# A change to a kernel

A Trainium2 kernel in raw Bass. Each change is traced through the code before it is run; then its result is given, and at the end why.

## The inputs

From the reference program:

~~~python
D_MODEL = 2048
BATCH = 1
SEQ = 256
DEPTH = 2
HEAD_DIM = 128
N_SLOTS = D_MODEL // HEAD_DIM
N_EVEN = (DEPTH + 1) // 2
N_ODD = DEPTH // 2
NSA_HEADS = 8
NSA_GROUPS = 2
NSA_HPG = NSA_HEADS // NSA_GROUPS
CMP_BLOCK = 32
CMP_STRIDE = 16
CMP_HIDDEN = 256
SEL_BLOCK = 64
SEL_TOP_N = 16
WINDOW = 512
MLA_HEADS = 8
MLA_Q_RANK = 512
MLA_KV_RANK = 256
MLA_NOPE = 128
MLA_ROPE = 64
MLA_V = 128
DSA_HEADS = 16
DSA_KV_HEADS = 4
IDX_HEADS = 16
IDX_DIM = 64
IDX_ROPE = 32
DSA_TOPK_MAX = 256
REL_BUCKETS = 32
REL_MAX_DIST = 128
FFN_HIDDEN = 4096
CONV_WIDTH = 3
ROPE_THETA = 10000.0
EPS = 1e-6
Q_BLOCK = 128
NEG = -1e30
FORCE = 1e9
EVEN_COLS = NSA_HEADS * HEAD_DIM + 6 * NSA_GROUPS * HEAD_DIM + 3 * NSA_HEADS + MLA_Q_RANK + MLA_KV_RANK + MLA_ROPE
EVEN_OUT = NSA_HEADS * HEAD_DIM + MLA_HEADS * MLA_V
ODD_COLS = DSA_HEADS * HEAD_DIM + 2 * DSA_KV_HEADS * HEAD_DIM + IDX_HEADS * IDX_DIM + IDX_DIM + IDX_HEADS
ODD_OUT = DSA_HEADS * HEAD_DIM
~~~

The reference program's inputs, by name, type and shape:

~~~text
x: float32 [1, 256, 2048]
c: float32 [1, 2048]
rel_bias: float32 [32, 16]
ada_w: float32 [2, 2, 2048, 6144]
ada_b: float32 [2, 2, 6144]
norm_g: float32 [2, 2, 2048]
ev_w_in: float32 [1, 2048, 3416]
ev_w_out: float32 [1, 2048, 2048]
nsa_qk_g: float32 [1, 2, 128]
cmp_pe: float32 [1, 2, 32, 128]
cmp_w1: float32 [1, 2, 4096, 256]
cmp_b1: float32 [1, 2, 256]
cmp_w2: float32 [1, 2, 256, 128]
cmp_b2: float32 [1, 2, 128]
mla_q_norm_g: float32 [1, 512]
mla_kv_norm_g: float32 [1, 256]
mla_w_uq: float32 [1, 512, 1536]
mla_w_ukv: float32 [1, 256, 2048]
mla_nope_g: float32 [1, 2, 128]
mla_rope_g: float32 [1, 2, 64]
od_w_in: float32 [1, 2048, 4176]
od_w_out: float32 [1, 2048, 2048]
dsa_qk_g: float32 [1, 2, 128]
ffn_w_up: float32 [2, 2048, 8192]
ffn_conv_w: float32 [2, 3, 8192]
ffn_conv_b: float32 [2, 8192]
ffn_w_down: float32 [2, 4096, 2048]
~~~

## The kernel

This version passes the check below. Parts that the changes do not touch are left out, as marked.

~~~python
import math
from contextlib import ExitStack, contextmanager
import numpy as np
import concourse.bass as bass
from concourse import mybir
F32 = mybir.dt.float32
F32R = mybir.dt.float32r
ALU = mybir.AluOpType
ACT = mybir.ActivationFunctionType
AX_X = mybir.AxisListType.X
P = 128
D = 2048
S = 256
ST = S // P
KT = D // P
HD = 128
NSA_H, NSA_G, MLA_H, DSA_H, DSA_KV = 8, 2, 8, 16, 4
# ... lines 18 to 21 left out
CMP_BLOCK, CMP_STRIDE, CMP_HID = 32, 16, 256
NCMP = S // CMP_STRIDE - 1
# ... lines 24 to 28 left out
E_Q, E_KV, E_GATE = 0, NSA_H * HD, NSA_H * HD + 6 * NSA_G * HD
E_CQ = E_GATE + 3 * NSA_H
E_CKV, E_KPE = E_CQ + Q_RANK, E_CQ + Q_RANK + KV_RANK
E_COLS = E_KPE + ROPE
# ... lines 33 to 38 left out
NB = 512
UK = 2
RING = 4
# ... lines 42 to 49 left out
PE_COL = P
CW_COL = 2 * P
CB_COL = CW_COL + 2 * 3 * 2 * FT
PRM = CB_COL + 2 * 2 * FT
C_ID, C_CAUSAL = 0, P
C_CMASK = C_CAUSAL + S
C_VALID = C_CMASK + ST * NCMP
# ... lines 57 to 65 left out
def constants():
# ... lines 67 to 70 left out
    ends = np.arange(NCMP) * CMP_STRIDE + CMP_BLOCK - 1
    dist = t[:, None] - ends[None, :]
    con[:, C_CMASK:C_VALID] = np.where(dist >= 0, 0.0, NEG).reshape(ST, P, NCMP).transpose(1, 0, 2).reshape(P, -1)
# ... lines 74 to 95 left out
    negrow = np.broadcast_to(np.where(j < S, 0.0, NEG).astype(np.float32), (SLOTS, REV))
# ... lines 97 to 99 left out
        self.handle, self.n = handle, 0
class Lane:
    def __init__(self, eng):
        self.eng, self.last = eng, None
    def done(self, ins, sig):
        ins.then_inc(sig.handle, 1)
        sig.n = sig.n + 1
        self.last = (sig, sig.n)
# ... lines 108 to 142 left out
def trunk_program(nc, x, c, rel_bias, ada_w, ada_b, norm_g, ev_w_in, ev_w_out, nsa_qk_g, cmp_pe, cmp_w1, cmp_b1,
# ... lines 144 to 156 left out
    with ctx:
# ... lines 158 to 171 left out
        with nc.sbuf_tensor("ring", [P, RING, UNIT], F32) as ring:
# ... lines 173 to 175 left out
        prm = sb("prm", [P, PRM])
# ... lines 177 to 183 left out
        st = sb("st", [P, 64])
# ... lines 185 to 187 left out
        cbias = sb("cbias", [P, ST, NCMP, NSA_H])
# ... lines 189 to 210 left out
        ps = ctx.enter_context(nc.psum_tensor("ps", [P, 8, 512], F32))
        toeplitz = nc.dram_tensor("toeplitz", (SLOTS, REV), F32, kind="Internal").ap()
        ident = con[:, C_ID:C_ID + P]
        causal = con[:, C_CAUSAL:C_CAUSAL + S]
        valid = con[:, C_VALID:C_VALID + ST]
        ev = wide[:, 0:ST * E_COLS].rearrange("p (t n) -> p t n", t=ST)
# ... lines 217 to 222 left out
        flat = side[:, 0:2 * CMP_BLOCK * 30].rearrange("p (a l r) -> p a l r", a=2, l=CMP_BLOCK)
# ... lines 224 to 231 left out
        kc = wide[0:NCMP, tail + 768:tail + 1024]
        vc = wide[0:NCMP, tail + 1024:tail + 1280]
        hid = wide[:, tail + 1280:tail + 1400].rearrange("p (a k r) -> p a k r", a=2, k=2)
        kcT = wide[:, tail + 1400:tail + 1400 + NSA_G * NCMP]
# ... lines 236 to 252 left out
        mean_q, mean_k = (st[:, 0:48].rearrange("p (t n) -> p t n", t=ST)[:, :, c0:c1] for c0, c1 in ((0, 16), (16, 24)))
# ... lines 254 to 280 left out
        (ev_sq, ev_var, ev_nrm, gates_raw, gates_ok, ek_T, ek_ok, flat_ok, hid_ok, kc_T, kc_sq, kc_var, kc_ok, kcT_ok,
         vc_ok, mla_out, mla_sq, mla_var, mla_nrm) = (sig(n) for n in (
             "ev_sq", "ev_var", "ev_nrm", "gates_raw", "gates_ok", "ek_T", "ek_ok", "flat_ok", "hid_ok", "kc_T", "kc_sq",
             "kc_var", "kc_ok", "kcT_ok", "vc_ok", "mla_out", "mla_sq", "mla_var", "mla_nrm"))
        (od_sq, od_var, od_nrm, dk_T, dk_ok, irope, iq_T, iq_ok, idx_mm, irel, isum) = (sig(n) for n in (
            "od_sq", "od_var", "od_nrm", "dk_T", "dk_ok", "irope", "iq_T", "iq_ok", "idx_mm", "irel", "isum"))
# ... lines 287 to 293 left out
        def _(sp):
            def row_load(r, at, src):
                n = src.shape[0]
                sp.dma_start(rows[at:at + n, r, :], src).then_inc(rows_in, 16)
# ... lines 298 to 311 left out
            for dst, src in ((con[:, :], k_con), (hot, k_hot), (negrow, k_neg), (tbl, rel_bias),
# ... lines 313 to 315 left out
                sp.dma_start(dst, src).then_inc(params_in, 16)
            sp.dma_start(x_sb[:, :, :], x.rearrange("o (t p) n -> p (o t) n", p=P)).then_inc(x_in, 16)
            def unit(idx, u, src, dst):
                if not (isinstance(idx, int) and idx < RING):
                    sp.wait_ge(unit_used.handle, idx - (RING - 1))
                sp.dma_start(dst, src).then_inc(landed[u % RING], 16)
            def matrix(first, w, units, c0, n, idx_extra=0):
                for u in range(units):
                    g = first + u
                    src = wsrc(w, u * UK, UK, c0, n).rearrange("(k p) n -> p k n", p=P)
                    dst = ring[:, g % RING, 0:UK * n].rearrange("p (k n) -> p k n", k=UK)
                    unit(g + idx_extra, g, src, dst)
# ... lines 328 to 333 left out
            for m, (kind, a, u) in enumerate(MIX + MIX_LATE):
# ... lines 335 to 383 left out
        def _(pool):
            lane = Lane(pool)
            lane.done(nc.gpsimd.memset(ones[:, :], 1.0), ones_ok)
            def clear(n, thirds):
                for t in thirds:
                    lane.done(nc.gpsimd.memset(acc[:, t, :], 0.0), acc_clear)
# ... lines 390 to 393 left out
            def load(m, n, t, k, extra=0):
# ... lines 395 to 400 left out
                src = w[k * P:(k + 1) * P, t * D:(t + 1) * D] if isinstance(k, int) else w[bass.ds(k * P, P), t * D:(t + 1) * D]
                pool.dma_start(slot, src).then_inc(landed_, 16)
# ... lines 403 to 409 left out
            for n in range(4):
# ... lines 411 to 416 left out
                with pool.Fori(0, MOD_PASSES[n]) as i:
                    for j, (t, step, k) in enumerate(MOD_PASS[n]):
                        load(first_mod(n) + j, n, t, i * step + k, i * per)
                for j, (t, k) in enumerate(MOD_REST[n]):
                    load(first_mod(n) + per * MOD_PASSES[n] + j, n, t, k)
        EV_UNITS = []
        for h in range(NSA_H):
# ... lines 424 to 447 left out
        EVA, ODA = Att("ev", EV_UNITS), Att("od", OD_UNITS)
        LAG = 2
        S_B, T_B, O_B, Q_B = 0, 2, 4, 6
        def q_cols(att, n):
# ... lines 452 to 456 left out
            return [ev[:, t, E_Q + h * HD:E_Q + (h + 1) * HD] for t in range(ST)]
        def kv_col(which, g):
            return E_KV + (which * NSA_G + g) * HD
        def pe_attention(pe, lane, att):
            units, qh = att.units, att.qh
            def queries(n):
# ... lines 463 to 469 left out
                if kind == "mla":
                    for t in range(ST):
                        nc.tensor.transpose(ps[0:ROPE, Q_B + 1, t * P:(t + 1) * P],
                                            qf[:, t, h * (HD + ROPE) + HD:(h + 1) * (HD + ROPE)], ident)
                    for t in range(ST):
                        nc.tensor.transpose(ps[:, Q_B, S + t * P:S + (t + 1) * P], kvf[:, t, h * 2 * HD:h * 2 * HD + HD], ident)
                    b = 0
                for t, col in enumerate(q_cols(att, n)):
                    ins = nc.tensor.transpose(ps[:, Q_B + b, t * P:(t + 1) * P], col, ident)
                lane.done(ins, att.q_raw)
            def logits(n):
# ... lines 481 to 486 left out
                if kind == "cmp":
                    g = h // (NSA_H // NSA_G)
                    for t in range(ST):
                        ins = nc.tensor.matmul(ps[:, b, t * P:t * P + NCMP], qs[:, t * P:(t + 1) * P],
                                               kcT[:, g * NCMP:(g + 1) * NCMP], start=True, stop=True)
                else:
                    for t, off, nk in ((1, 0, S), (0, S, P)):
# ... lines 494 to 502 left out
                        for j, (l, r) in enumerate(parts):
                            ins = nc.tensor.matmul(ps[:, b, off:off + nk], l, r, start=j == 0, stop=j == len(parts) - 1)
                lane.done(ins, att.s_ok)
            def output(n):
# ... lines 507 to 512 left out
                if kind == "cmp":
                    for t in range(ST):
                        ins = nc.tensor.transpose(ps[0:NCMP, b, t * P:(t + 1) * P], p[:, t * NCMP:(t + 1) * NCMP], ident)
                else:
                    nc.tensor.transpose(ps[:, b, 0:P], p[:, S:S + P], ident)
                    nc.tensor.transpose(ps[:, b, P:2 * P], p[:, 0:P], ident)
                    ins = nc.tensor.transpose(ps[:, b, 2 * P:3 * P], p[:, P:2 * P], ident)
                lane.done(ins, att.t_ok)
            def values(n):
# ... lines 522 to 529 left out
                if kind == "cmp":
                    ins = nc.tensor.matmul(o, vc[:, g * HD:(g + 1) * HD], PT[0:NCMP, n % 2, 0:S], start=first, stop=last)
                else:
                    v = {"slc": lambda t: ev[:, t, kv_col(3, g):kv_col(3, g) + HD],
                         "win": lambda t: ev[:, t, kv_col(5, g):kv_col(5, g) + HD],
# ... lines 535 to 544 left out
                lane.done(ins, att.o_ok)
# ... lines 546 to 555 left out
        def _(pe):
# ... lines 557 to 561 left out
            for r, (n, at) in enumerate(((ROWS_A, 0), (2 * CMP_BLOCK, PE_COL), (P, CW_COL), (P, CW_COL + P),
                                         (P, CW_COL + 2 * P), (P, CB_COL))):
                ins = nc.tensor.transpose(ps[:, r // 4, (r % 4) * P:(r % 4) * P + n], rows[0:n, r, :], con[0:n, C_ID:C_ID + n])
            lane.done(ins, prm_T)
            ins = nc.tensor.matmul(ps[0:SLOTS, 2, 0:REV], tbl[:, :], hotr, start=True, stop=True)
            lane.done(ins, rev_mm)
            for t in range(ST):
                for j in range(NCMP):
                    d0 = FWD0 + t * P - CMP_STRIDE * j - (CMP_BLOCK - 1)
                    ins = nc.tensor.matmul(ps[:, 3, (t * NCMP + j) * NSA_H:(t * NCMP + j + 1) * NSA_H],
                                           hotf[:, d0:d0 + P], tbl[:, 0:NSA_H], start=True, stop=True)
            lane.done(ins, cb_mm)
# ... lines 574 to 578 left out
            lane.done(ins, flipped)
            pe.wait_ge(bias_ok.handle, 8)
            def modulation(n):
# ... lines 582 to 587 left out
                lane.done(ins, cols_done)
            def normed(n, banks):
                pe.wait_ge(xn_ok.handle, 2 * (n + 1))
                for b in banks:
# ... lines 592 to 595 left out
                    for k in range(2):
                        for t in range(ST):
                            ins = nc.tensor.transpose(ps[:, 4 + b % 4, k * S + t * P:k * S + (t + 1) * P],
                                                      xn[:, t, (2 * b + k) * P:(2 * b + k + 1) * P], ident)
                    lane.done(ins, xT)
            h_parts = ((lambda k: hT_hi[:, k, :]), (lambda k: hT_lo[:, k, :]))
            act_parts = ((lambda k: act_hi[:, k, :]), (lambda k: act_lo[:, k, :]))
            def rows_block(name, first, units, n, bank, left, extra=0, pairs_before=None):
                for u in range(units):
# ... lines 605 to 618 left out
                    lane.done(ins, unit_used)
# ... lines 620 to 630 left out
            def gate_rows(n):
# ... lines 632 to 634 left out
                lane.done(ins, gate_red)
            def out_side(name, n, units, left):
                rows_block(name, 0, units, NB, 0, left, pairs_before=PAIRS_BEFORE[n, "out"])
                if n % 2 == 1:
                    pe.wait_ge(up_pair.handle, 32 * (n // 2 + 1))
                gate_rows(n)
                rows_block(name, units, units, NB, 2, left)
                for b in range(2):
                    pe.wait_ge(res_out.handle, 4 * n + 1 + b)
                    rows_block(name, units * (2 + b), units, NB, 2 * b, left)
            def up(name, f):
                def one_pass(i):
                    for s in range(2):
                        if f > 0 or not isinstance(i, int):
                            pe.wait_ge(up_pair.handle, i * 8 + (32 * f + 4 * s - 4))
                        for gv in range(2):
                            for u in range(8):
                                at = 16 * s + 8 * gv + u
                                g = PLAN[name] + at
                                if isinstance(i, int) and at < 8:
                                    pe.wait_ge(h_lo.handle, PAIRS_BEFORE[2 * f + 1, "in"] + u + 1)
                                w_hi, w_lo = (r[:, g % RING, :].rearrange("p (k n) -> p k n", k=UK) for r in (ring_hi, ring_lo))
                                for k in range(UK):
                                    pe.wait_ge(lo_ok.handle, i * (32 * UK) + nth(name, at, k))
                                    for q in range(4):
                                        o = ps[:, 4 * s + 2 * gv + q // 2, (q % 2) * S:(q % 2 + 1) * S]
                                        hi, lo = (w[:, k, q * P:(q + 1) * P] for w in (w_hi, w_lo))
                                        start, stop = u == 0 and k == 0 and q % 2 == 0, u == 7 and k == UK - 1
                                        kt = u * UK + k
                                        nc.tensor.matmul(o, hi, hT_hi[:, kt, :], start=start, stop=False, skip_group_check=True)
                                        nc.tensor.matmul(o, hi, hT_lo[:, kt, :], start=False, stop=False, skip_group_check=True)
                                        ins = nc.tensor.matmul(o, lo, hT_hi[:, kt, :], start=False, stop=stop,
                                                               skip_group_check=True)
                                lane.done(ins, unit_used)
                one_pass(0)
# ... lines 670 to 686 stand in the diff
                        pe.wait_ge(ek_ok.handle, b + 1)
                    else:
                        pe.wait_ge(flat_ok.handle, 4)
                    for k in range(2):
                        col = (E_CQ + (2 * b + k) * P) if b < 2 else E_CKV + k * P
                        for t in range(ST):
                            ins = nc.tensor.transpose(ps[:, 4 + b, k * S + t * P:k * S + (t + 1) * P], ev[:, t, col:col + P], ident)
                    lane.done(ins, ek_T)
                pe.wait_ge(flat_ok.handle, 8)
                for t in range(ST):
                    ins = nc.tensor.transpose(ps[0:ROPE, 7, t * P:(t + 1) * P], ev[:, t, E_KPE:E_KPE + ROPE], ident)
                lane.done(ins, ek_T)
                pe.wait_ge(ek_ok.handle, 9)
                def mix(units):
                    for kind, a, u in units:
                        g = mix_end(kind, a, u) - 1
                        if kind == "mla" and a >= 2 and u == 0:
                            pe.wait_ge(mla_out.handle, a - 1)
                        wait_unit(g)
                        if kind == "cmp":
                            w = ring[:, g % RING, :].rearrange("p (l n) -> p l n", l=4)
                            for l in range(4):
                                for hc in range(2):
                                    ins = nc.tensor.matmul(ps[:, 4 + 2 * a + hc, 0:NSA_G * NCMP], w[:, l, hc * P:(hc + 1) * P],
                                                           flat[:, a, 4 * u + l, :], start=(u == 0 and l == 0), stop=(u == 7 and l == 3))
                        else:
                            w = ring[:, g % RING, :].rearrange("p (k n) -> p k n", k=UK)
                            first, tiles = (8, Q_RANK // P) if a < 3 else (12, KV_RANK // P)
                            for k in range(UK):
                                kt = u * UK + k
                                for t in range(ST):
                                    ins = nc.tensor.matmul(ps[:, 2 * (a % 2) + t, :], hT[:, first + kt, t * P:(t + 1) * P], w[:, k, :],
                                                           start=kt == 0, stop=kt == tiles - 1)
                        lane.done(ins, unit_used)
                mix(MIX)
                pe.wait_ge(hid_ok.handle, 4)
                for a in range(2):
                    for g in range(NSA_G):
                        o = ps[0:NCMP, 4 + a, g * HD:(g + 1) * HD]
                        for hc in range(2):
                            nc.tensor.matmul(o, hid[:, a, hc, g * NCMP:(g + 1) * NCMP], w2[:, a, hc, :], start=hc == 0, stop=False)
                        ins = nc.tensor.matmul(o, ones[0:1, 0:NCMP], b2[0:1, a * HD:(a + 1) * HD], start=False, stop=True)
                lane.done(ins, kc_T)
                mix(MIX_LATE)
                pe.wait_ge(kc_ok.handle, 2)
                for g in range(NSA_G):
                    ins = nc.tensor.transpose(ps[:, 6, g * NCMP:(g + 1) * NCMP], kc[:, g * HD:(g + 1) * HD], con[0:NCMP, C_ID:C_ID + NCMP])
                lane.done(ins, kc_T)
                pe.wait_ge(kcT_ok.handle, 1)
# ... lines 736 to 745 stand in the diff
                                                  od[:, t, O_K + j * HD:O_K + (j + 1) * HD], ident)
                lane.done(ins, dk_T)
                pe.wait_ge(irope.handle, 3)
                for t in range(ST):
                    ins = nc.tensor.transpose(ps[:, 6, t * P:(t + 1) * P], ikd[:, t, :], ident)
                lane.done(ins, dk_T)
                def pair_T(p):
                    if p >= 2:
                        pe.wait_ge(iq_ok.handle, p - 1)
                    for t in range(ST):
                        ins = nc.tensor.transpose(ps[:, p % 2, t * P:(t + 1) * P], od[:, t, O_IQ + p * P:O_IQ + (p + 1) * P], ident)
                    lane.done(ins, iq_T)
                pair_T(0)
                pe.wait_ge(dk_ok.handle, 3)
                for p in range(IDX_H // 2):
                    if p + 1 < IDX_H // 2:
                        pair_T(p + 1)
                    pe.wait_ge(iq_ok.handle, p + 1)
                    for e in range(2):
                        hh = 2 * p + e
                        if hh >= 4:
                            pe.wait_ge(irel.handle, hh - 3)
                        r = slice(e * IDX_D, (e + 1) * IDX_D)
                        nc.tensor.matmul(ps[:, 2 + hh % 4, 0:S], iqT[r, p % 2, P:2 * P], ikT[r, 0:S], start=True, stop=True)
                        ins = nc.tensor.matmul(ps[:, 2 + hh % 4, S:S + P], iqT[r, p % 2, 0:P], ikT[r, 0:P], start=True, stop=True)
                        lane.done(ins, idx_mm)
# ... lines 772 to 777 stand in the diff
                if n > 0:
                    pe.wait_ge(gate_ok.handle, 4 * n)
                if n > 0:
                    modulation(n)
                normed(n, range(3))
                if n == 0:
                    modulation(n)
                normed(n, range(3, 8))
                if n == 0:
                    in_proj("ev_in", n, 3, E_COLS, 0)
                    even_mixer()
                    out_side("ev_out", n, 8, h_parts)
                elif n == 2:
                    in_proj("od_in", n, 4, O_COLS, 7)
                    odd_mixer()
                    out_side("od_out", n, 8, h_parts)
                else:
                    up(f"up{n // 2}", n // 2)
                    pe.wait_ge(up_pair.handle, 32 * (n // 2) + 28)
                    out_side(f"down{n // 2}", n, 16, act_parts)
        @block.scalar
        def _(act):
            lane = Lane(act)
            def run(sig_, out_, in_, f, chain=False, **kw):
                if chain:
                    lane.after()
                ins = nc.scalar.activation(out_, in_, f, **kw)
                if sig_ is not None:
                    lane.done(ins, sig_)
            def x_squares(b, scratch=sgate):
                for t in range(ST):
                    run(xsq, scratch[:, 0:2, :].rearrange("p b s -> p (b s)"), x_sb[:, t, b * NB:(b + 1) * NB], ACT.Square, chain=True,
                        scale=D ** -0.5, accum_out=xst[:, b, t:t + 1])
            def x_norm(n):
                act.wait_ge(xsd.handle, 2 * n + 1)
                run(xsq, xst[:, 0, :], xst[:, 0, :], ACT.Sqrt)
            act.wait_ge(prm_ok.handle, 4)
            run(cs_ok, cs[:, :], prm[:, ROWS["c"][0]:ROWS["c"][0] + KT], ACT.Silu)
# ... lines 816 to 853 left out
            def proj(name, pairs, cols, dst, sq):
                def blk(unit_end, bank, c0, n):
                    act.wait_ge(unit_used.handle, unit_end)
                    for t in range(ST):
                        d = dst[:, t, c0:c0 + n] if isinstance(c0, int) else dst[:, t, bass.ds(c0, n)]
                        run(proj_out if t == 1 else None, d, ps[:, bank + t, 0:n], ACT.Copy)
                def squares4(i, at):
                    lane.after()
                    for t in range(ST):
                        for h in range(4):
                            col, c0 = 8 * pairs * t + 4 * at + h, at * NB + h * HD
                            src = dst[:, t, c0:c0 + HD] if isinstance(i, int) else dst[:, t, bass.ds(i * (2 * NB) + c0, HD)]
                            mean = st[:, col:col + 1] if isinstance(i, int) else st[:, bass.ds(i * 8 + col, 1)]
                            run(sq, squared[:, 4 * t + h, :], src, ACT.Square, scale=HD ** -0.5, accum_out=mean)
# ... lines 868 to 910 left out
            def squares(sig_, col, src, width):
                run(sig_, scr[:, 0:width], src, ACT.Square, chain=True, scale=width ** -0.5, accum_out=st[:, col:col + 1])
            def attention(att):
                units, qh = att.units, att.qh
                def queries(n):
# ... lines 916 to 923 left out
                    if kind == "mla":
                        run(None, qpT[:, q % 2, :], ps[0:ROPE, Q_B + 1, 0:S], ACT.Copy, scale=(HD + ROPE) ** -0.5)
                        run(None, knT[:, q % 2, :], ps[:, Q_B, S:2 * S], ACT.Copy, scale=prm[:, ROWS["nope_g"][0] + 1:ROWS["nope_g"][0] + 2])
                    g = {"dsa": 1, "mla": 2}.get(kind, 0)
                    run(att.q_ok, qT[:, q % 2, :], ps[:, bank, 0:S], ACT.Copy, scale=gs[:, g:g + 1])
                def exps(n):
                    kind, h = units[n]
                    act.wait_ge(att.l_ok.handle, n + 1)
                    for t, off, nk in ((1, 0, S), (0, S, P)):
                        if kind == "cmp":
                            off, nk = t * NCMP, NCMP
                        run(att.p_ok if t == 0 else None, L[:, n % 3, off:off + nk], L[:, n % 3, off:off + nk], ACT.Exp, scale=-1.0,
                            bias=nmx[:, n % 3, t:t + 1], accum_out=sm[:, n % 3, t:t + 1])
                def scale(n):
                    kind, h = units[n]
                    act.wait_ge(att.w_ok.handle, n + 1)
                    for t, off, nk in ((1, 0, S), (0, S, P)):
                        if kind == "cmp":
                            off, nk = t * NCMP, NCMP
                        run(att.scaled if t == 0 else None, L[:, n % 3, off:off + nk], L[:, n % 3, off:off + nk], ACT.Copy,
                            scale=rw[:, n % 3, t:t + 1])
                def probs(n):
                    kind, h = units[n]
                    act.wait_ge(att.t_ok.handle, n + 1)
                    if n >= 2:
                        act.wait_ge(att.o_ok.handle, n - 1)
                    if kind == "cmp":
                        run(att.pt_ok, PT[0:NCMP, n % 2, 0:S], ps[0:NCMP, T_B + n % 2, 0:S], ACT.Copy)
                    else:
                        run(att.pt_ok, PT[:, n % 2, :], ps[:, T_B + n % 2, 0:3 * P], ACT.Copy)
                queries(0)
                for n in range(len(units) + LAG):
                    queries(n + 1)
                    if n < len(units):
                        exps(n)
                    if 1 <= n <= len(units):
                        scale(n - 1)
                    if n >= LAG:
                        probs(n - LAG)
            def even_mixer():
                lane.after()
                for t in range(ST):
                    for j, (c0, wd) in enumerate(((E_CQ, Q_RANK), (E_CKV, KV_RANK), (E_KPE, ROPE))):
                        squares(ev_sq, 48 + 3 * t + j, ev[:, t, c0:c0 + wd], wd)
# ... lines 968 to 974 stand in the diff
                for b in range(3):
                    act.wait_ge(ek_T.handle, 3 + b)
                    for k in range(2):
                        col = ROWS["qn_g"][0] + 2 * b + k
                        run(ek_ok, hT[:, 8 + 2 * b + k, :], ps[:, 4 + b, k * S:(k + 1) * S], ACT.Copy, scale=prm[:, col:col + 1])
                act.wait_ge(ek_T.handle, 6)
                run(ek_ok, kpT[:, :], ps[0:ROPE, 7, 0:S], ACT.Copy)
                def hidden(a):
                    act.wait_ge(unit_used.handle, mix_end("cmp", a, 7))
                    for hc in range(2):
                        col = ROWS["b1"][0] + 2 * a + hc
                        run(hid_ok, hid[:, a, hc, :], ps[:, 4 + 2 * a + hc, 0:NSA_G * NCMP], ACT.Gelu_apprx_tanh, bias=prm[:, col:col + 1])
                def mla_block(b):
                    act.wait_ge(unit_used.handle, mix_end("mla", b, 1 if b < 3 else 0))
                    for t in range(ST):
                        d = qf[:, t, b * NB:(b + 1) * NB] if b < 3 else kvf[:, t, (b - 3) * NB:(b - 2) * NB]
                        run(mla_out if t == 1 else None, d, ps[:, 2 * (b % 2) + t, :], ACT.Copy)
                    heads = {0: (0, 1), 1: (2, 3, 4), 2: (5, 6, 7)}.get(b, (2 * (b - 3), 2 * (b - 3) + 1))
                    n = 0
                    for t in range(ST):
                        for h in heads:
                            q0, k0 = h * (HD + ROPE), h * 2 * HD
                            for j, src, wd in (((0, qf[:, t, q0:q0 + HD], HD), (1, qf[:, t, q0 + HD:q0 + HD + ROPE], ROPE)) if b < 3
                                               else ((2, kvf[:, t, k0:k0 + HD], HD),)):
# ... lines 999 to 1004 stand in the diff
                    elif kind == "mla" and (a >= 3 or u == 1):
                        mla_block(a)
                        if a == 2:
                            act.wait_ge(mla_var.handle, 1)
                            run(mla_sq, mean_q, mean_q, ACT.Sqrt)
                act.wait_ge(kc_T.handle, 1)
                for g in range(NSA_G):
                    run(kc_sq, scr[0:NCMP, g * HD:(g + 1) * HD], ps[0:NCMP, 4, g * HD:(g + 1) * HD], ACT.Square, scale=HD ** -0.5,
                        accum_out=st[0:NCMP, 60 + g:61 + g])
                act.wait_ge(kc_var.handle, 1)
                run(kc_sq, st[0:NCMP, 60:62], st[0:NCMP, 60:62], ACT.Sqrt)
                for b in (4, 5, 6):
                    mla_block(b)
                act.wait_ge(mla_var.handle, 2)
                run(mla_sq, mean_k, mean_k, ACT.Sqrt)
                act.wait_ge(kc_T.handle, 2)
                run(kcT_ok, kcT, ps[:, 6, 0:NSA_G * NCMP], ACT.Copy, scale=prm[:, ROWS["nsa_g"][0] + 1:ROWS["nsa_g"][0] + 2])
                highs("ev_out", 0, AHEAD)
                attention(EVA)
                act.wait_ge(EVA.o_out.handle, NSA_H + MLA_H)
            def odd_mixer():
                act.wait_ge(od_var.handle, 1)
                run(od_sq, st[:, :], st[:, :], ACT.Sqrt)
                run(ident_ok, ident_r[:, :], ident, ACT.Copy)
                act.wait_ge(dk_T.handle, 1)
                for b in range(2):
                    run(dk_ok, kT[:, 2 * b:2 * b + 2, :], ps[:, 4 + b, :].rearrange("p (k s) -> p k s", k=2), ACT.Copy,
                        scale=prm[:, ROWS["dsa_g"][0] + 1:ROWS["dsa_g"][0] + 2])
                act.wait_ge(dk_T.handle, 2)
                run(dk_ok, ikT, ps[:, 6, 0:S], ACT.Copy)
                for p in range(IDX_H // 2):
                    act.wait_ge(iq_T.handle, p + 1)
                    if p >= 2:
                        act.wait_ge(idx_mm.handle, 2 * p - 2)
                    run(iq_ok, iqT[:, p % 2, :], ps[:, p % 2, 0:S], ACT.Copy)
                    for e in range(2):
                        hh = 2 * p + e
                        act.wait_ge(idx_mm.handle, hh + 1)
                        if hh >= 2:
                            act.wait_ge(isum.handle, hh - 1)
                        run(irel, rel[:, hh % 2, :], ps[:, 2 + hh % 4, 0:3 * P], ACT.Relu)
# ... lines 1046 to 1077 left out
            for n in range(4):
                normed(n)
                if n == 0:
                    proj("ev_in", 3, E_COLS, ev, ev_sq)
# ... lines 1082 to 1091 left out
        def _(dve):
            lane = Lane(dve)
            v = nc.vector
            def put(ins, sig_=None):
                lane.done(ins, sig_ if sig_ is not None else dve_s)
            dve.wait_ge(prm_T.handle, 1)
            for a, b in ((0, ROWS_A), (PE_COL, PE_COL + 2 * CMP_BLOCK), (CW_COL, 4 * P), (4 * P, PRM)):
                put(v.tensor_copy(prm[:, a:b], ps[:, a // 512, a % 512:a % 512 + b - a]), prm_ok)
            dve.wait_ge(rev_mm.handle, 1)
            put(v.tensor_tensor(rev, ps[0:SLOTS, 2, 0:REV], negrow, ALU.add), rev_ok)
            lane.after()
            for j, (name, sc) in enumerate((("nsa_g", HD ** -0.5), ("dsa_g", HD ** -0.5), ("nope_g", (HD + ROPE) ** -0.5))):
                put(v.tensor_scalar(gs[:, j:j + 1], prm[:, ROWS[name][0]:ROWS[name][0] + 1], sc, None, ALU.mult))
            dve.wait_ge(cs_ok.handle, 1)
            def mod_unit(m, t, col, extra=0):
# ... lines 1107 to 1109 left out
                put(v.scalar_tensor_tensor(acc[:, t, :], slot, col, acc[:, t, :], ALU.mult, ALU.add), ada_used)
# ... lines 1111 to 1113 left out
            def first_sums():
# ... lines 1115 to 1122 left out
                put(v.tensor_tensor(cbias[:, :, :, :].rearrange("p t j h -> p (t j) h"),
                                    ps[:, 3, 0:ST * NCMP * NSA_H].rearrange("p (a h) -> p a h", h=NSA_H),
                                    con[:, C_CMASK:C_VALID].unsqueeze(2).broadcast_to([P, ST * NCMP, NSA_H]), ALU.add), cb_ok)
# ... lines 1126 to 1146 left out
            def normed(n):
                dve.wait_ge(xsq.handle, 9 * n + 8)
                put(v.tensor_tensor(xst[:, 0:2, :], xst[:, 0:2, :], xst[:, 2:4, :], ALU.add))
                lane.after()
                put(v.scalar_tensor_tensor(xst[:, 0, :], xst[:, 0, :], EPS, xst[:, 1, :], ALU.add, ALU.add), xsd)
# ... lines 1152 to 1171 left out
            def modulate(n):
# ... lines 1173 to 1175 left out
                put(v.scalar_tensor_tensor(modc[:, 1, :], ps[:, 7, KT:2 * KT], 1.0, prm[:, g0:g0 + KT], ALU.add, ALU.mult), modc_ok)
                lane.after()
                before = PAIRS_BEFORE[n, "in"]
                for b in range(1, 8, 2):
                    dve.wait_ge(xT.handle, 8 * n + b + 1)
                    for k in range(2):
                        kt = 2 * b + k
                        put(v.tensor_scalar(hT[:, kt, :], ps[:, 4 + b % 4, k * S:(k + 1) * S], modc[:, 1, kt:kt + 1],
                                            modc[:, 0, kt:kt + 1], ALU.mult, ALU.add), hT_dve)
# ... lines 1185 to 1190 left out
            def residual(name, n, units, b):
# ... lines 1192 to 1199 left out
                for t in range(ST):
                    put(v.tensor_tensor(x_sb[:, t, cols], x_sb[:, t, cols], rtmp[:, t, :], ALU.add), res_out if t == 1 else None)
# ... lines 1202 to 1248 left out
            def rotate(x1, x2, cos, sin, tmp, sig_):
# ... lines 1250 to 1257 left out
                put(v.tensor_tensor(x2, c_, d_, ALU.add), sig_)
            def scale_heads(x3, r, heads, sig_):
                put(v.tensor_tensor(x3, x3, r.unsqueeze(2).broadcast_to([P, heads, x3.shape[2]]), ALU.mult), sig_)
            def attention(att, n_sub, every):
                units, qh = att.units, att.qh
                def logits(n):
# ... lines 1264 to 1267 left out
                    lane.after()
                    src = ps[:, S_B + n % 2, :]
                    l = L[:, n % 3, :]
                    for t, off, nk in ((1, 0, S), (0, S, P)):
                        if kind == "cmp":
                            i0, o, b = src[:, t * P:t * P + NCMP], l[:, t * NCMP:(t + 1) * NCMP], cbias[:, t, :, h]
                        else:
                            i0, o = src[:, off:off + nk], l[:, off:off + nk]
                            b0 = 0 if t == 1 else P
                            b = causal[:, b0:S] if kind == "mla" else bias[:, h, b0:S]
                        put(v.tensor_tensor_reduce(o, i0, b, -1.0, -TAKEN, ALU.add, ALU.min, nmx[:, n % 3, t:t + 1]),
                            att.l_ok if t == 0 else None)
                def weights(n):
                    kind, h = units[n]
                    dve.wait_ge(att.p_ok.handle, n + 1)
                    lane.after()
                    gated = kind in ("cmp", "slc", "win")
                    put(v.reciprocal(rw[:, n % 3, :], sm[:, n % 3, :]), None if gated else att.w_ok)
                    if gated:
                        lane.after()
                        col = E_GATE + 3 * h + ("cmp", "slc", "win").index(kind)
                        put(v.tensor_tensor(rw[:, n % 3, :], rw[:, n % 3, :], ev[:, :, col], ALU.mult), att.w_ok)
                def output(n):
                    if n not in att.last_of:
                        return
                    q = qh[n]
                    dve.wait_ge(att.o_ok.handle, n + 1)
                    put(v.tensor_copy(hT[:, q, :], ps[:, O_B + q % 2, 0:S]), att.o_out)
                for n in range(len(units) + 5):
                    if n < len(units):
                        logits(n)
                    if 0 <= n - 1 < len(units):
                        weights(n - 1)
                    if 0 <= n - 4 < len(units):
                        output(n - 4)
# ... lines 1303 to 1308 stand in the diff
                put(v.reciprocal(st[:, 0:54], st[:, 0:54]))
                lane.after()
# ... lines 1311 to 1317 stand in the diff
                        put(v.tensor_scalar(ev[:, t, c0:c0 + wd], ev[:, t, c0:c0 + wd], st[:, 48 + 3 * t + j:49 + 3 * t + j],
                                            None, ALU.mult), ev_nrm)
                    put(v.scalar_tensor_tensor(ev[:, t, E_KPE:E_KPE + ROPE], ev[:, t, E_KPE:E_KPE + ROPE], st[:, 50 + 3 * t:51 + 3 * t],
                                               ropeg[:, ROPE:2 * ROPE], ALU.mult, ALU.mult), ev_nrm)
                H2 = ROPE // 2
                for t in range(ST):
# ... lines 1324 to 1337 stand in the diff
                for _ in range(CMP_REST):
                    rest_unit(0)
                dve.wait_ge(mla_sq.handle, 32)
                put(v.tensor_scalar(mean_q, mean_q, EPS, None, ALU.add), mla_var)
                dve.wait_ge(mla_sq.handle, 32 + 1)
                put(v.reciprocal(mean_q, mean_q))
                lane.after()
                for t in range(ST):
                    q3 = qf[:, t, :].rearrange("p (h d) -> p h d", h=MLA_H)
                    scale_heads(q3[:, :, 0:HD], mean_q[:, t, 0:8], MLA_H, mla_nrm)
                    scale_heads(q3[:, :, HD:HD + ROPE], mean_q[:, t, 8:16], MLA_H, mla_nrm)
                    lane.after()
                    put(v.tensor_tensor(q3[:, :, HD:HD + ROPE], q3[:, :, HD:HD + ROPE],
                                        ropeg[:, 0:ROPE].unsqueeze(1).broadcast_to([P, MLA_H, ROPE]), ALU.mult), mla_nrm)
                    cos, sin = (con[:, c0 + t * H2:c0 + (t + 1) * H2].unsqueeze(1).broadcast_to([P, MLA_H, H2])
                                for c0 in (C_COS64, C_SIN64))
                    tmp = [L[:, :, :].rearrange("p b s -> p (b s)")[:, j * 256:(j + 1) * 256].rearrange("p (h d) -> p h d", h=MLA_H)
                           for j in range(4)]
                    rotate(q3[:, :, HD:HD + H2], q3[:, :, HD + H2:HD + ROPE], cos, sin, tmp, mla_nrm)
                for _ in range(MLA_REST):
                    rest_unit(0)
                dve.wait_ge(kc_sq.handle, 2)
                put(v.tensor_scalar(st[0:NCMP, 60:62], st[0:NCMP, 60:62], EPS, None, ALU.add), kc_var)
                put(v.tensor_copy(vc[:, :], ps[0:NCMP, 5, 0:NSA_G * HD]), vc_ok)
                dve.wait_ge(kc_sq.handle, 3)
                put(v.reciprocal(st[0:NCMP, 60:62], st[0:NCMP, 60:62]))
                lane.after()
                for g in range(NSA_G):
                    put(v.tensor_scalar(kc[:, g * HD:(g + 1) * HD], ps[0:NCMP, 4, g * HD:(g + 1) * HD], st[0:NCMP, 60 + g:61 + g],
                                        None, ALU.mult), kc_ok)
                dve.wait_ge(mla_sq.handle, 32 + 16 + 1)
                put(v.tensor_scalar(mean_k, mean_k, EPS, None, ALU.add), mla_var)
                dve.wait_ge(mla_sq.handle, 32 + 16 + 2)
                put(v.reciprocal(mean_k, mean_k))
                lane.after()
                for t in range(ST):
                    scale_heads(kvf[:, t, :].rearrange("p (h d) -> p h d", h=MLA_H)[:, :, 0:HD], mean_k[:, t, :], MLA_H, mla_nrm)
# ... lines 1375 to 1377 left out
            def odd_mixer():
                Hf = IDX_ROPE // 2
                dve.wait_ge(proj_out.handle, 16)
                for t in range(ST):
                    iq3 = od[:, t, O_IQ:O_IK].rearrange("p (h d) -> p h d", h=IDX_H)
                    c1, s1 = (con[:, c0 + t * Hf:c0 + (t + 1) * Hf] for c0 in (C_COS32, C_SIN32))
                    c3, s3 = (a.unsqueeze(1).broadcast_to([P, IDX_H, Hf]) for a in (c1, s1))
# ... lines 1385 to 1393 left out
                put(v.tensor_scalar(st[:, :], st[:, :], EPS, None, ALU.add), od_var)
                dve.wait_ge(od_sq.handle, 65)
                put(v.reciprocal(st[:, :], st[:, :]))
                lane.after()
                for t in range(ST):
                    scale_heads(od[:, t, O_K:O_V].rearrange("p (h d) -> p h d", h=DSA_KV), st[:, 32 * t + 16:32 * t + 20], DSA_KV, od_nrm)
                for t in range(ST):
                    scale_heads(od[:, t, 0:O_K].rearrange("p (h d) -> p h d", h=DSA_H), st[:, 32 * t:32 * t + 16], DSA_H, od_nrm)
                for hh in range(IDX_H):
                    dve.wait_ge(irel.handle, hh + 1)
                    lane.after()
                    for t, off, nk in ((1, 0, S), (0, S, P)):
                        w = od[:, t, O_IW + hh:O_IW + hh + 1]
                        r = rel[:, hh % 2, off:off + nk]
                        o = isc[:, off:off + nk]
                        if hh == 0:
                            ins = v.tensor_scalar(o, r, w, None, ALU.mult)
                        else:
                            ins = v.scalar_tensor_tensor(o, r, w, o, ALU.mult, ALU.add)
                        put(ins, isum if t == 0 else None)
                    if due(hh, IDX_H, INDEX_REST):
                        rest_unit(2)
                lane.after()
                for t, off, nk in ((1, 0, S), (0, S, P)):
                    o = isc[:, off:off + nk]
                    put(v.tensor_tensor(o, o, causal[:, S - nk:S], ALU.add))
# ... lines 1420 to 1434 left out
            def up_tile(f, before, r, s, dst, extra=0):
                q, b = BANK_TURNS[r], r % 2
                dve.wait_ge(up_conv.handle, extra + (32 * f + before + 1))
                for gv in range(2):
                    for tap in range(2):
# ... lines 1440 to 1443 left out
                        put(v.scalar_tensor_tensor(cb, u, cw_now[:, s, 1 - tap, gv, q:q + 1], cb, ALU.mult, ALU.add),
# ... lines 1445 to 1447 left out
                put(v.tensor_tensor(dst, sgate[:, b, :], cbuf[:, b, 1, :], ALU.mult), up_pair)
            def up(name, f):
                n = 2 * f + 1
                per = len(MOD_PASS[n])
                cw4 = prm[:, CW_COL + f * 6 * FT:CW_COL + (f + 1) * 6 * FT].rearrange("p (j g t) -> p j g t", j=3, g=2)
                cb3 = prm[:, CB_COL + f * 2 * FT:CB_COL + (f + 1) * 2 * FT].rearrange("p (g t) -> p g t", g=2)
# ... lines 1454 to 1456 left out
                def one_pass(i):
                    loop_cs(n, i)
                    j = 0
                    for s in range(2):
# ... lines 1461 to 1463 left out
                        for u in range(16):
                            if not (first and u < AHEAD):
                                low(name, 16 * s + u, i * 32)
                            if not first and u % 4 == 2:
                                at = 4 * s - 4 + BANK_TURNS[u // 4]
                                dst = actF[:, at * S:(at + 1) * S] if isinstance(i, int) else actF[:, bass.ds(i * (8 * S) + at * S, S)]
                                up_tile(f, 4 * s - 4 + u // 4, u // 4, 1 - s, dst, i * 8)
# ... lines 1471 to 1507 left out
~~~

## The check

Each version is built for the chip and then run in the instruction-level simulator with its race detector on. The run must end, and the outputs must be finite and agree with the reference within bounds. A version can fail by a data race, a semaphore race, a deadlock, NaN or inf, wrong values, a read of memory that it has not written, or a refusal by the build. The simulator fills memory that was never written with NaN and refuses most reads of bytes that still belong to an earlier tile.

## Change 1, to the kernel above

~~~diff
--- before.py
+++ after.py
@@ -670,17 +670,17 @@
                 with lane.loop(1, 4, {unit_used: 32}, unit_used) as i:
                     one_pass(i)
             def even_mixer():
-                pe.wait_ge(ev_nrm.handle, 14)
-                for j, (which, g) in enumerate(((2, 0), (2, 1), (4, 0), (4, 1))):
-                    for t in range(ST):
-                        ins = nc.tensor.transpose(ps[:, 4 + j // 2, (j % 2) * S + t * P:(j % 2) * S + (t + 1) * P],
-                                                  ev[:, t, kv_col(which, g):kv_col(which, g) + HD], ident)
-                lane.done(ins, ek_T)
                 for a in range(2):
                     for g in range(NSA_G):
                         for t in range(ST):
                             ins = nc.tensor.transpose(ps[:, 6 + a, g * S + t * P:g * S + (t + 1) * P],
                                                       ev[:, t, kv_col(a, g):kv_col(a, g) + HD], ident)
+                lane.done(ins, ek_T)
+                pe.wait_ge(ev_nrm.handle, 12)
+                for j, (which, g) in enumerate(((2, 0), (2, 1), (4, 0), (4, 1))):
+                    for t in range(ST):
+                        ins = nc.tensor.transpose(ps[:, 4 + j // 2, (j % 2) * S + t * P:(j % 2) * S + (t + 1) * P],
+                                                  ev[:, t, kv_col(which, g):kv_col(which, g) + HD], ident)
                 lane.done(ins, ek_T)
                 for b in range(3):
                     if b < 2:
@@ -736,10 +736,11 @@
                 pe.wait_ge(vc_ok.handle, 1)
                 pe.wait_ge(mla_nrm.handle, 10)
                 pe.wait_ge(gates_ok.handle, 1)
+                pe.wait_ge(ev_nrm.handle, 14)
                 pe_attention(pe, lane, EVA)
                 pe.wait_ge(EVA.o_out.handle, NSA_H + MLA_H)
             def odd_mixer():
-                pe.wait_ge(od_nrm.handle, 4)
+                pe.wait_ge(od_nrm.handle, 2)
                 for j in range(DSA_KV):
                     for t in range(ST):
                         ins = nc.tensor.transpose(ps[:, 4 + j // 2, (j % 2) * S + t * P:(j % 2) * S + (t + 1) * P],
@@ -772,6 +773,7 @@
                 pe.wait_ge(irel.handle, IDX_H)
                 pe.wait_ge(sel_ok.handle, 1)
                 pe.wait_ge(ident_ok.handle, 1)
+                pe.wait_ge(od_nrm.handle, 4)
                 pe_attention(pe, lane, ODA)
                 pe.wait_ge(ODA.o_out.handle, DSA_H)
             for n in range(4):
@@ -968,7 +970,7 @@
                 act.wait_ge(ev_var.handle, 1)
                 run(ev_sq, st[:, 0:54], st[:, 0:54], ACT.Sqrt)
                 run(gates_raw, ev[:, :, E_GATE:E_GATE + 3 * NSA_H], ev[:, :, E_GATE:E_GATE + 3 * NSA_H], ACT.Sigmoid)
-                act.wait_ge(ek_T.handle, 1)
+                act.wait_ge(ek_T.handle, 2)
                 for b in range(2):
                     run(ek_ok, kT[:, 2 * b:2 * b + 2, :], ps[:, 4 + b, :].rearrange("p (k s) -> p k s", k=2), ACT.Copy,
                         scale=prm[:, ROWS["nsa_g"][0] + 1:ROWS["nsa_g"][0] + 2])
@@ -999,6 +1001,7 @@
                                 run(mla_sq, msq[:, n % 6, 0:wd], src, ACT.Square, chain=n % 6 == 0, scale=wd ** -0.5,
                                     accum_out=st[:, 24 * t + 8 * j + h:24 * t + 8 * j + h + 1])
                                 n += 1
+                act.wait_ge(ev_nrm.handle, 14)
                 for kind, a, u in MIX:
                     if (kind, u) == ("cmp", 7):
                         hidden(a)
@@ -1303,6 +1306,14 @@
                     if n % every == every - 1:
                         rest_unit(n_sub)
             def even_mixer():
+                dve.wait_ge(ek_T.handle, 1)
+                for a in range(2):
+                    for g in range(NSA_G):
+                        for hh in range(2):
+                            src = ps[:, 6 + a, g * S + 16 * hh:g * S + 16 * hh + 240].rearrange("p (j l) -> p j l", l=16)
+                            dst = flat[:, a, 16 * hh:16 * hh + 16, g * NCMP:(g + 1) * NCMP].rearrange("p l j -> p j l")
+                            pe_ = prm[:, PE_COL + a * 32 + 16 * hh:PE_COL + a * 32 + 16 * hh + 16]
+                            put(v.tensor_tensor(dst, src, pe_.unsqueeze(1).broadcast_to([P, NCMP, 16]), ALU.add), flat_ok)
                 dve.wait_ge(ev_sq.handle, 54)
                 put(v.tensor_scalar(st[:, 0:54], st[:, 0:54], EPS, None, ALU.add), ev_var)
                 dve.wait_ge(ev_sq.handle, 55)
@@ -1311,7 +1322,6 @@
                 for t in range(ST):
                     r = st[:, 24 * t:24 * t + 24]
                     hd = lambda c0, k: ev[:, t, c0:c0 + k * HD].rearrange("p (h d) -> p h d", h=k)
-                    scale_heads(hd(E_Q, NSA_H), r[:, 0:8], 8, ev_nrm)
                     scale_heads(hd(kv_col(2, 0), 2), r[:, 12:14], 2, ev_nrm)
                     scale_heads(hd(kv_col(4, 0), 2), r[:, 16:18], 2, ev_nrm)
                     for j, (c0, wd) in enumerate(((E_CQ, Q_RANK), (E_CKV, KV_RANK))):
@@ -1324,14 +1334,8 @@
                     cos, sin = (con[:, c0 + t * H2:c0 + (t + 1) * H2] for c0 in (C_COS64, C_SIN64))
                     rotate(ev[:, t, E_KPE:E_KPE + H2], ev[:, t, E_KPE + H2:E_KPE + ROPE], cos, sin,
                            [scr[:, j * H2:(j + 1) * H2] for j in range(4)], ev_nrm)
-                dve.wait_ge(ek_T.handle, 2)
-                for a in range(2):
-                    for g in range(NSA_G):
-                        for hh in range(2):
-                            src = ps[:, 6 + a, g * S + 16 * hh:g * S + 16 * hh + 240].rearrange("p (j l) -> p j l", l=16)
-                            dst = flat[:, a, 16 * hh:16 * hh + 16, g * NCMP:(g + 1) * NCMP].rearrange("p l j -> p j l")
-                            pe_ = prm[:, PE_COL + a * 32 + 16 * hh:PE_COL + a * 32 + 16 * hh + 16]
-                            put(v.tensor_tensor(dst, src, pe_.unsqueeze(1).broadcast_to([P, NCMP, 16]), ALU.add), flat_ok)
+                for t in range(ST):
+                    scale_heads(ev[:, t, E_Q:E_Q + NSA_H * HD].rearrange("p (h d) -> p h d", h=NSA_H), st[:, 24 * t:24 * t + 8], NSA_H, ev_nrm)
                 dve.wait_ge(gates_raw.handle, 1)
                 gc = ev[:, :, E_GATE:E_GATE + 3 * NSA_H].rearrange("p t (h c) -> p t h c", c=3)[:, :, :, 0]
                 put(v.tensor_tensor(gc, gc, valid.unsqueeze(2).broadcast_to([P, ST, NSA_H]), ALU.mult), gates_ok)
~~~

### Trace

1. Hunks in order.
- PE `even_mixer`: the raw compressed-KV transposes (banks 6, 7) go first with no `ev_nrm` wait. The normalized-K transposes (banks 4, 5) follow `ev_nrm` 12.
- PE: `ev_nrm` 14 is added before EVA.
- PE odd: `od_nrm` goes 4 to 2, with 4 awaited before ODA.
- ACT: `ek_T` goes 1 to 2 before the `kT` copies. `ev_nrm` 14 is added before `MIX`.
- DVE: the `flat` block moves to the front on `ek_T` 1. The Q `scale_heads` moves behind the rotations.

2. Counts of `ev_nrm`. The old wait of 14 must equal 6 per t (Q, two K pairs, CQ, CKV, KPE) = 12, plus one per `rotate` = 2. The MLA count agrees: 2+1+1 per t gives 8, plus 2 for `mean_k` gives the awaited 10. New order: 5 per t = 10, rotations 11 and 12, Q 13 and 14. At 12, both K pairs, CQ, CKV and the rotated KPE are finished, which is everything counted by `ev_nrm` that PE transposes before attention.

3. Counts of `ek_T`. Raw transposes give 1, normalized K 2, b=0,1,2 give 3,4,5, and KPE 6. ACT waits 2, then `3 + b`, then 6; DVE waits 1 for raw. Each waiter gets the matching producer, and only PE increments.

4. Are the raw columns written when PE reads them? `kv_col(0,0)` to `kv_col(1,1)+HD` is columns 1024 to 1535, exactly block 2 of the projection. ACT writes it in `blk`, signalling `proj_out`. Blocks run to number 6 (3416 columns), and their outputs use bank pairs 0/1 and 2/3. PE's own projection waits are left out; reuse of the first pair by block 4 requires the evacuation of block 2. The absence of a direct wait here therefore does not show a race.

5. Banks 6 and 7: the latest earlier users are `normed` transposes, read by ACT and DVE into `hT`, and modulation in bank 7. The projection matmuls consume the values derived from those reads, so they precede these transposes on PE. Afterwards b=2 rewrites bank 6 behind `flat_ok` 4 (the four a=0 reads), and KPE rewrites bank 7 behind `flat_ok` 8. Banks 4 and 5 are rewritten for b=0,1 behind `ek_ok` 1 and 2. Different banks do not collide, so ACT reading banks 0 to 3 meanwhile is clean.

6. Does the early `flat` write hit live data? It is `side[:, 0:1920]`. PE readers of anything older precede `ek_T` 1 through PE's in-order matmuls. ACT may still be running `squared` or `scr` squares. Where those live is left out, so an overlap cannot be shown; this stays a residual risk. `prm` was written by DVE long before.

7. Statistics. Q scaling reads `st[:, 24*t:24*t+8]`. ACT's MLA squares write `st[:, 24*t+8*j+h]`, the same columns. Formerly the `ek_T` chain behind `ev_nrm` 14 ordered them; now ACT's explicit `ev_nrm` 14 before the `MIX` loop does. The `kc_sq` writes to 60 and 61 come later on ACT.

8. Q data: `q_cols` transposes from `ev` occur only in `pe_attention`, behind the new 14. Q scaling needs the reciprocal, whose `lane.after()` was passed earlier on DVE. Gates use other columns and still wait `gates_raw`.

9. MLA matmuls write banks 0 to 3. Could the last projection block still be being read there? `ev_nrm` 12 follows `ev_sq` 55, which ACT issues after every projection copy, so the removed stricter wait is not needed.

10. Cycle check. DVE waits `ek_T` 1; PE reaches it after its projection without needing mixer work from DVE. DVE next waits `ev_sq` 54 and 55; ACT needs `ev_var` 1, which DVE gives after `flat`. PE's 12 and ACT's 14 come from DVE code that needs nothing later from either. No loop closes.

11. Odd side: DVE issues K scaling for t=0,1 first, giving `od_nrm` 2, then Q, giving 4. PE's first transposes read K only; `ikd` waits `irope` 3, and index queries lie outside `0:O_K`. Both `od_nrm` values follow `od_sq` 65 and `proj_out` 16, so ACT's bank and `st` reads are covered. ODA's Q reads sit behind 4.

12. Weighing: every dropped guarantee seen has a replacement at its consumer. Riskiest is the early `flat` write with its raw transposes; `dve.wait_ge(ek_T.handle, 1)` orders the PSUM read, while the aliasing in `side` is unprinted. The forecast is a pass.

Verdict before the run: it passes the check (chance of passing: 77 in 100).

### Result

The version passed the check.

## Why change 1 passed

A near version failed with a data race:

~~~text
RaceCondition: Single-core race (core 0)
WRITE(st) without proper synchronization with prior op READ(st) which is DVE instruction #245, but this WRITE is only synchronized with DVE instructions through #244.
Prior Instruction I-15151 : DVE TensorTensor out=[dt.float32@wide_set:[[8352, 128], [1, 1024]]] in=[dt.float32@wide_set:[[8352, 128], [1, 1024]], dt.float32@st_set:[[64, 128], [1, 8], [0, 128]]] op=AluOpType.mult  update:S[ev_nrm]++1
[cut]
~~~

From that version to this one:

~~~diff
--- before.py
+++ after.py
@@ -1002,4 +1002,5 @@
                                     accum_out=st[:, 24 * t + 8 * j + h:24 * t + 8 * j + h + 1])
                                 n += 1
+                act.wait_ge(ev_nrm.handle, 14)
                 for kind, a, u in MIX:
                     if (kind, u) == ("cmp", 7):
~~~

The easiest place to break was the reuse of `st`. Q scaling now comes after the rotations and reads `st[:, 24 * t:24 * t + 8]`. ACT's MLA squares write `st[:, 24 * t + 8 * j + h:...]`, which for `j` = 0 are the same columns.

In the kernel before the change, PE waited for `ev_nrm` 14 before its first mixer transposes, so every `unit_used` count from `mix` came after both Q scalings. PE now runs the raw transposes with no `ev_nrm` wait and waits only for 12 before the normalized-K transposes, still ahead of `mix`. The two Q scalings are increments 13 and 14, so `unit_used` no longer covers them. `act.wait_ge(ev_nrm.handle, 14)` before ACT's `MIX` loop does.

The near version lacks only that line. Its prior access is a DVE TensorTensor of 1024 columns that reads 8 columns of `st` and increments `ev_nrm`: Q scaling, #245. The write was synchronized only through #244, likely the last rotation instruction, at `ev_nrm` 12. The writer is cut from the message; it is likely an MLA square's `accum_out`.

The rule comes from the message and the code: a write must be ordered after every earlier read of the same bytes, and a wait for 12 does not cover increments 13 and 14. `pe.wait_ge(ev_nrm.handle, 14)` before EVA guards the Q data separately. Behaviour on a chip was not run.

The trace in hindsight. The forecast was right. Step 7 decided it: it found the shared `st` columns, the lost order through PE, and ACT's explicit wait for 14. The near version's message matches that step. Recounted, `ev_nrm` is 10 + 2 + 2 = 14, and the `ek_T` values are 1 to 6. 

Step 12 ranked the early `flat` write as riskiest, while the near run shows the `st` reuse. Steps 4 and 6 rested on left-out lines: PE's projection waits and bank turns, and what else lives in `side`. The pass settles both doubts for the simulator only. Step 2 inferred one `ev_nrm` increment per `rotate`, whose body is partly left out; the totals agree.

To carry over. When a consumer's semaphore threshold is lowered so that some producer work can move later, list the other engines that relied on that wait through a chain, and check scratch columns they overwrite that the delayed work still reads.
